# A change to a kernel

A Trainium2 kernel in Tile. Each change is traced through the code before it is run; then its result is given, and at the end why.

## The inputs

From the reference program:

~~~python
D_MODEL = 1024
BATCH = 1
SEQ = 512
DEPTH = 2
D_MIX = D_MODEL
N_MIXERS = 4
D_GROUP = D_MIX // N_MIXERS
HEAD_DIM = 64
N_HEADS = D_GROUP // HEAD_DIM
CONF_KERNEL = 31
SHORT_KERNEL = 3
POOL_WINDOWS = (2, 4, 8, 16)
POOL_GROUP = D_GROUP // len(POOL_WINDOWS)
CHUNK = 128
D_FF = 2816
N_IN_PIECES = 8
D_IN = N_IN_PIECES * D_GROUP
FFN_RESIDUAL = 0.5
EPS = 1e-6
kernel_name = "hybrid_macaron_parallel_conv_pool_gmlp"
_first_inputs = setup_inputs
_narrow_inputs = setup_inputs
~~~

The reference program's inputs, by name, type and shape:

~~~text
x: float32 [1, 512, 1024]
ffn1_norm: float32 [2, 1024]
ffn1_w1: float32 [2, 1024, 2816]
ffn1_w3: float32 [2, 1024, 2816]
ffn1_w2: float32 [2, 2816, 1024]
mix_norm: float32 [2, 1024]
w_in: float32 [2, 1024, 2048]
conf_conv_w: float32 [2, 31, 256]
conf_conv_b: float32 [2, 256]
conf_ln_g: float32 [2, 256]
conf_ln_b: float32 [2, 256]
sconv_w: float32 [2, 3, 256]
pool_w: float32 [2, 4, 64, 64]
pool_scale: float32 [2, 256]
gmlp_ln_g: float32 [2, 256]
gmlp_ln_b: float32 [2, 256]
gmlp_w_s: float32 [2, 4, 128, 128]
gmlp_b_s: float32 [2, 4, 128]
w_out: float32 [2, 1024, 1024]
ffn2_norm: float32 [2, 1024]
ffn2_w1: float32 [2, 1024, 2816]
ffn2_w3: float32 [2, 1024, 2816]
ffn2_w2: float32 [2, 2816, 1024]
final_norm: float32 [1024]
~~~

## The kernel

This version passes the check below.

~~~python
from contextlib import ExitStack
import numpy as np
import concourse.bass as bass
import concourse.tile as tile
from concourse import mybir
from concourse._compat import with_exitstack
from concourse.masks import make_identity
F32 = mybir.dt.float32
F32R = mybir.dt.float32r
AF = mybir.ActivationFunctionType
ALU = mybir.AluOpType
P = 128
T = 512
D = 1024
KD = D // P
DFF = 2816
KF = DFF // P
KH = KF // 2
DEPTH = 2
EPS = 1e-6
TAPS = 31
NB = T // P
WARM = 40
SUB = [(0, 2), (2, 2), (4, 2), (6, 2), (8, 2), (10, 1)]
MIX_ORDER = (4, 5, 2, 3, 6, 7)
C_CW = 0
C_CB = C_CW + 2 * TAPS
C_CG = C_CB + 2
C_CBB = C_CG + 2
C_SW = C_CBB + 2
C_PS = C_SW + 6
C_LAYER = C_PS + 2
C_IW = DEPTH * C_LAYER
C_R16 = C_IW + 2
C_ALL = C_R16 + 32
@with_exitstack
def trunk(ctx: ExitStack, tc: tile.TileContext, x, par, gains, tab, w13, w2, wi, wg, wo, out):
    nc = tc.nc
    V, S, G, PE = nc.vector, nc.scalar, nc.gpsimd, nc.tensor
    const = ctx.enter_context(tc.tile_pool(name="const", bufs=1))
    acts = ctx.enter_context(tc.tile_pool(name="acts", bufs=1))
    wts = ctx.enter_context(tc.tile_pool(name="wts", bufs=4))
    tmp = ctx.enter_context(tc.tile_pool(name="tmp", bufs=2))
    small = ctx.enter_context(tc.tile_pool(name="small", bufs=2))
    psm = ctx.enter_context(tc.tile_pool(name="psm", bufs=8, space=bass.MemoryType.PSUM))
    mean_w = const.tile([P, P], F32, name="mean_w")
    V.memset(mean_w, 1.0 / 256.0)
    ones = const.tile([P, 4], F32, name="ones")
    V.memset(ones, 1.0)
    expo = const.tile([P, 4], F32, name="expo")
    V.memset(expo, -0.5)
    warm = const.tile([P, 4], F32, name="warm")
    S.activation(warm, ones, AF.Silu)
    xt = [acts.tile([P, D], F32, name=f"x{b}", tag=f"x{b}") for b in range(NB)]
    def load_gain(i):
        g = tmp.tile([P, D], F32, tag="gain", name=f"gain{i}", bufs=1)
        nc.sync.dma_start(g, gains[i])
        return g
    for b in (2, 3):
        nc.sync.dma_start(xt[b], x[b])
    first_gain = load_gain(0)
    ident = const.tile([P, P], F32, name="ident")
    make_identity(nc, ident)
    def bank(name, shape=(P, T)):
        return psm.tile(list(shape), F32, tag="ps", name=name)
    def load(src, shape, name):
        raw = wts.tile(list(shape), F32, tag="raw", name=f"raw_{name}", bufs=4)
        nc.sync.dma_start(raw, src)
        return raw
    def split_w(raw, shape, name, pool=None, tags=("whi", "wlo")):
        pool = pool or wts
        hi = pool.tile(list(shape), F32R, tag=tags[0], name=f"whi_{name}")
        S.copy(hi, raw)
        lo = pool.tile(list(shape), F32R, tag=tags[1], name=f"wlo_{name}")
        V.tensor_tensor(lo, raw, hi.bitcast(F32), ALU.subtract)
        return hi, lo
    def load_w(src, ncol, name):
        return split_w(load(src, (P, ncol), name), (P, ncol), name)
    def mm3(ps, sh, sl, mh, ml, first, last, more=False):
        PE.matmul(ps, sh, mh, start=first, stop=False, skip_group_check=more)
        PE.matmul(ps, sh, ml, start=False, stop=False, skip_group_check=more)
        PE.matmul(ps, sl, mh, start=False, stop=last, skip_group_check=more)
    def rsqrt(v, n, name):
        y = small.tile([P, n], F32, tag=f"ry{n}", name=f"ry_{name}")
        G.tensor_tensor(y, v, expo[:, 0:n], ALU.pow)
        return y
    class Norm:
        def __init__(self, name, index):
            self.name, self.index = name, index
            self.ss, self.xn = {}, {}
            self.gain = None
            self.hi = self.lo = None
        def square(self, b, c):
            with tc.high_priority(offset=400):
                if b not in self.ss:
                    self.ss[b] = small.tile([P, 2], F32, tag="ss", name=f"ss_{self.name}{b}", bufs=4)
                sq = tmp.tile([P, T], F32, tag="sq", name=f"sq_{self.name}{b}{c}", bufs=1)
                S.activation(
                    sq, xt[b][:, c * T : (c + 1) * T], AF.Square, scale=1.0 / 32.0,
                    accum_out=self.ss[b][:, c : c + 1],
                )
        def scale(self, b):
            with tc.high_priority(offset=400):
                if self.gain is None:
                    self.gain = first_gain if self.index == 0 else load_gain(self.index)
                v = small.tile([P, 1], F32, tag="nv", name=f"nv_{self.name}{b}", bufs=4)
                ss = self.ss[b]
                V.tensor_scalar(v, ss[:, 0:1], ss[:, 1:2], EPS, ALU.add, ALU.add)
                y = rsqrt(v, 1, f"{self.name}{b}")
                xn = tmp.tile([P, D], F32, tag="xn", name=f"xn_{self.name}{b}")
                V.scalar_tensor_tensor(xn, xt[b], y, self.gain, ALU.mult, ALU.mult)
                self.xn[b] = xn
        def turn(self, b):
            with tc.high_priority(offset=400):
                if self.hi is None:
                    self.hi = [acts.tile([P, 4, T], F32R, tag=f"gh{q}", name=f"gh{q}_{self.name}") for q in range(2)]
                    self.lo = [acts.tile([P, 4, T], F32R, tag=f"gl{q}", name=f"gl{q}_{self.name}") for q in range(2)]
                s = slice(b * P, (b + 1) * P)
                for q in range(2):
                    ps = bank(f"pt_{self.name}{b}{q}", (P, 4, P))
                    for k in range(4):
                        c = (4 * q + k) * P
                        PE.transpose(ps[:, k], self.xn[b][:, c : c + P], ident)
                    S.copy(self.hi[q][:, :, s], ps)
                    V.tensor_tensor(self.lo[q][:, :, s], ps, self.hi[q][:, :, s].bitcast(F32), ALU.subtract)
        def h(self, k):
            return self.hi[k // 4][:, k % 4]
        def l(self, k):
            return self.lo[k // 4][:, k % 4]
        def last(self, b):
            self.scale(b)
            nc.sync.dma_start(out[b], self.xn[b])
    HALF = (slice(0, 256), slice(256, 512))
    def up(f, nrm, turns, name):
        a = [
            [acts.tile([P, n, T], F32, tag=f"a{h}{j}", name=f"a{h}{j}_{name}") for j, (_, n) in enumerate(SUB)]
            for h in range(2)
        ]
        s1, s2 = [], []
        def sums(j):
            n = SUB[j][1]
            a11, a21 = a[0][j][:, :, HALF[0]], a[0][j][:, :, HALF[1]]
            a22 = a[1][j][:, :, HALF[1]]
            t1 = acts.tile([P, n, 256], F32, tag=f"S{j}", name=f"s1_{name}{j}")
            V.tensor_tensor(t1, a21, a22, ALU.subtract)
            t2 = acts.tile([P, n, 256], F32, tag=f"U{j}", name=f"s2_{name}{j}")
            V.tensor_tensor(t2, t1, a11, ALU.subtract)
            V.tensor_tensor(a21, a11, a21, ALU.subtract)
            s1.append(t1)
            s2.append(t2)
        def out_of(p1, p3, h, j, i, k):
            sg = tmp.tile([P, T], F32, tag="sg", name=f"sg_{name}{k}", bufs=2)
            S.activation(sg, p1, AF.Silu)
            V.tensor_tensor(a[h][j][:, i], p3, sg, ALU.mult)
        order = [(h, j, i) for j, (_, n) in enumerate(SUB) for h in range(2) for i in range(n)]
        heads = []
        for h, j, i in order[:2]:
            k = h * KH + SUB[j][0] + i
            ps = [bank(f"p{e}_{name}{k}") for e in (1, 3)]
            w = [load_w(w13[f, k, e], D, f"{name}{'ab'[e]}{k}") for e in range(2)]
            heads.append((h, j, i, k, ps, w))
        for r in (1, 0):
            for _, _, _, _, ps, w in heads:
                for e in range(2):
                    for k in range(KD):
                        c = slice(k * P, (k + 1) * P)
                        mm3(
                            ps[e][:, HALF[r]], w[e][0][:, c], w[e][1][:, c],
                            nrm.h(k)[:, HALF[r]], nrm.l(k)[:, HALF[r]], k == 0, k == KD - 1,
                        )
            if r == 1:
                turns()
        for h, j, i, k, ps, _ in heads:
            out_of(ps[0], ps[1], h, j, i, k)
        for h, j, i in order[2:]:
            kf = h * KH + SUB[j][0] + i
            ps = []
            for e in range(2):
                w = load_w(w13[f, kf, e], D, f"{name}{'ab'[e]}{kf}")
                p = bank(f"p{2 * e + 1}_{name}{kf}")
                for k in range(KD):
                    c = slice(k * P, (k + 1) * P)
                    mm3(p, w[0][:, c], w[1][:, c], nrm.h(k), nrm.l(k), k == 0, k == KD - 1)
                ps.append(p)
            out_of(ps[0], ps[1], h, j, i, kf)
            if h == 1 and i == SUB[j][1] - 1:
                sums(j)
        return a, s1, s2
    def down(f, a, s1, s2, nxt, name, end=False):
        tt = [acts.tile([P, 4, T], F32, tag=("gh0", "gh1", "gl0")[q], name=f"tt{q}_{name}") for q in range(3)]
        def tview(j):
            n = SUB[j][1]
            return tt[j // 2][:, (j % 2) * 2 : (j % 2) * 2 + n]
        def piece(r, c, j, m):
            k, n = SUB[j]
            return load(w2[f, r, c, :, k : k + n], (P, n, T), f"{name}{m}{j}")
        def wsplit(raw, j, m):
            return split_w(raw, (P, SUB[j][1], T), f"{name}{m}{j}")
        def asplit(src, j, m):
            n = SUB[j][1]
            hi = acts.tile([P, n, 256], F32R, tag="ah", name=f"ah_{name}{m}{j}", bufs=6)
            S.copy(hi, src)
            lo = acts.tile([P, n, 256], F32R, tag="al", name=f"al_{name}{m}{j}", bufs=6)
            V.tensor_tensor(lo, src, hi.bitcast(F32), ALU.subtract)
            return hi, lo
        def product(banks, j, av, wv, more=False, tiles=(0, 1)):
            n = SUB[j][1]
            for t in tiles:
                ts = slice(t * P, (t + 1) * P)
                for i in range(n):
                    mm3(
                        banks[t], av[0][:, i, ts], av[1][:, i, ts], wv[0][:, i], wv[1][:, i],
                        not more and j == 0 and i == 0, j == len(SUB) - 1 and i == n - 1, more,
                    )
        def add(r, c, t, ps, sign):
            b = 2 * r + t
            xs = xt[b][:, c * T : (c + 1) * T]
            with tc.high_priority(offset=400):
                V.scalar_tensor_tensor(xs, ps, 0.5 * sign, xs, ALU.mult, ALU.add)
        def quarter(r, h, j):
            return a[h][j][:, :, HALF[r]]
        J = range(len(SUB))
        Z = [bank(f"pz{t}_{name}") for t in range(2)]
        X = [bank(f"px{t}_{name}") for t in range(2)]
        for j in J:
            b11 = piece(0, 0, j, "a")
            av, wv = asplit(quarter(0, 0, j), j, "a"), wsplit(b11, j, "a")
            product(X, j, av, wv)
            b12 = piece(0, 1, j, "b")
            V.tensor_tensor(tview(j), b11, b12, ALU.add)
            av, wv = asplit(s1[j], j, "b"), wsplit(tview(j), j, "b")
            product(Z, j, av, wv)
        for t in range(2):
            add(0, 0, t, X[t], 1)
            add(1, 1, t, Z[t], 1)
        Q = [bank(f"pq{t}_{name}") for t in range(2)]
        for j in J:
            b12, b22 = piece(0, 1, j, "c"), piece(1, 1, j, "d")
            V.tensor_tensor(b12, b12, b22, ALU.add)
            av, wv = asplit(quarter(1, 0, j), j, "c"), wsplit(b12, j, "c")
            product(Q, j, av, wv)
            V.tensor_tensor(tview(j), tview(j), b22, ALU.add)
            av, wv = asplit(s2[j], j, "d"), wsplit(tview(j), j, "d")
            product(X, j, av, wv, True)
        for t in range(2):
            add(1, 1, t, Q[t], -1)
            add(0, 1, t, X[t], -1)
            add(1, 0, t, X[t], 1)
            add(1, 1, t, X[t], -1)
            nxt.square(2 + t, 1)
        W = [bank(f"pw{t}_{name}") for t in range(2)]
        for j in J:
            b21 = piece(1, 0, j, "e")
            av, wv = asplit(quarter(0, 1, j), j, "e"), wsplit(b21, j, "e")
            V.tensor_tensor(s2[j], s2[j], quarter(0, 1, j), ALU.add)
            product(W, j, av, wv)
            V.tensor_tensor(tview(j), tview(j), b21, ALU.add)
            av, wv = asplit(quarter(1, 1, j), j, "f"), wsplit(tview(j), j, "f")
            product(Q, j, av, wv, True)
        for t in range(2):
            add(1, 0, t, Q[t], 1)
            nxt.square(2 + t, 0)
            if end:
                nxt.last(2 + t)
            else:
                nxt.scale(2 + t)
        for t in range(2):
            add(0, 0, t, W[t], 1)
            nxt.square(t, 0)
        held = []
        for j in J:
            b22 = piece(1, 1, j, "g")
            av, wv = asplit(s2[j], j, "g"), wsplit(b22, j, "g")
            if j < 4:
                product(Z, j, av, wv, True)
            else:
                held.append((j, av, wv))
            if j == 3 and not end:
                for t in range(2):
                    nxt.turn(2 + t)
        for t in range(2):
            for j, av, wv in held:
                product(Z, j, av, wv, True, (t,))
            add(0, 1, t, Z[t], 1)
            nxt.square(t, 1)
            if end:
                nxt.last(t)
            else:
                nxt.scale(t)
    def ffn(f, nrm, nxt, name, turns, end=False):
        down(f, *up(f, nrm, turns, name), nxt, name, end)
    class Scratch:
        def __init__(self, nm):
            self.nm = nm
            self.f32 = [f"S{j}" for j in range(5)] + [f"U{j}" for j in range(5)] + ["ah"] * 6 + ["al"] * 6
            self.pairs = {F32: ["a13", "a14"], F32R: [f"a0{j}" for j in range(5)] + [f"a1{j}" for j in range(3)]}
            self.half = {F32: None, F32R: None}
        def __call__(self, name, dt=F32, shape=(P, T)):
            if dt == F32 and self.f32:
                tag = self.f32.pop(0)
                return acts.tile(list(shape), F32, tag=tag, name=name, bufs=6 if tag in ("ah", "al") else 1)
            if self.half[dt] is None:
                pair = acts.tile([P, 2, T], dt, tag=self.pairs[dt].pop(0), name=f"pair_{name}")
                self.half[dt] = pair[:, 1]
                flat = pair[:, 0]
            else:
                flat = self.half[dt]
                self.half[dt] = None
            if len(shape) == 3:
                flat = flat.rearrange("p (a b) -> p a b", a=shape[1])
            return flat
    def mixers(l, nrm, nxt, turns):
        base = l * C_LAYER
        nm = f"L{l}"
        scratch = Scratch(nm)
        def col(c):
            return pt[:, c : c + 1]
        tg, tw, tp = (scratch(f"tab{i}_{nm}") for i in range(3))
        ws = scratch(f"ws_{nm}", shape=(P, 4, P))
        for i, t in enumerate((tg, tw, tp)):
            nc.sync.dma_start(t, tab[l, i])
        G.affine_select(
            ws, tw.rearrange("p (h t) -> p h t", t=P),
            pattern=[[0, 4], [1, P]], compare_op=ALU.is_ge, fill=0.0, base=0, channel_multiplier=-1,
        )
        def proj_w(mt):
            return load_w(wi[l, mt], D, f"{nm}i{mt}")
        def proj_mm(p, w, c=slice(0, T)):
            for k in range(KD):
                ks = slice(k * P, (k + 1) * P)
                mm3(p[:, c], w[0][:, ks], w[1][:, ks], nrm.h(k)[:, c], nrm.l(k)[:, c], k == 0, k == KD - 1)
        def proj(mt):
            w = proj_w(mt)
            p = bank(f"pi_{nm}{mt}")
            proj_mm(p, w)
            return p
        wgt = load_w(wg[l, :, 0:D], D, f"{nm}g0"), load_w(wg[l, :, D : 2 * D], D, f"{nm}g1")
        vn = [None, None]
        def values(bp):
            pv = bank(f"pgv_{nm}{bp}", (P, 2, 256))
            for bb in range(2):
                b = 2 * bp + bb
                bs = slice(b * P, (b + 1) * P)
                for k in range(KD):
                    w = wgt[k // 4]
                    c = slice((k % 4) * 256, (k % 4 + 1) * 256)
                    mm3(pv[:, bb, :], nrm.h(k)[:, bs], nrm.l(k)[:, bs], w[0][:, c], w[1][:, c], k == 0, k == KD - 1)
            vt = scratch(f"gv_{nm}{bp}", shape=(P, 2, 256))
            st = small.tile([P, 2, 6], F32, tag="bst", name=f"bst_{nm}{bp}")
            mv = small.tile([P, 2, 2], F32, tag="bmv", name=f"bmv_{nm}{bp}")
            var = small.tile([P, 2], F32, tag="bva", name=f"bva_{nm}{bp}")
            for bb in range(2):
                V.bn_stats(st[:, bb], pv[:, bb])
                V.bn_aggr(mv[:, bb], st[:, bb])
            V.tensor_scalar_add(var, mv[:, :, 1], EPS)
            rs = rsqrt(var, 2, f"gl_{nm}{bp}")
            V.scalar_tensor_tensor(var, mv[:, :, 0], -1.0, rs, ALU.mult, ALU.mult)
            for bb in range(2):
                S.activation(
                    vt[:, bb], pv[:, bb], AF.Identity, bias=var[:, bb : bb + 1], scale=rs[:, bb : bb + 1]
                )
            V.tensor_tensor(vt, vt, tg[:, None, 0:256].broadcast_to([P, 2, 256]), ALU.mult)
            V.tensor_tensor(vt, vt, tg[:, None, 256:512].broadcast_to([P, 2, 256]), ALU.add)
            vn[bp] = vt
        ya = []
        def gated(j, pg, pv):
            g = scratch(f"cg_{nm}{j}")
            S.activation(g, pg, AF.Sigmoid)
            v = scratch(f"cv_{nm}{j}")
            V.tensor_tensor(v, pv, g, ALU.mult)
            ya.append((v, g))
        values(1)
        wgate, wval = proj_w(2), proj_w(0)
        pg, pv = bank(f"pi_{nm}2"), bank(f"pi_{nm}0")
        proj_mm(pg, wgate, HALF[1])
        proj_mm(pv, wval, HALF[1])
        turns()
        proj_mm(pg, wgate, HALF[0])
        proj_mm(pv, wval, HALF[0])
        gated(0, pg, pv)
        pg = proj(3)
        gated(1, pg, proj(1))
        values(0)
        mix = {}
        def pool(j):
            pp = proj(10 + j)
            xp = scratch(f"px_{nm}{j}")
            S.copy(xp, pp)
            bufs = [scratch(f"pw_{nm}{j}{i}") for i in range(2)]
            cur = xp
            for i, w in enumerate((1, 2) if j == 0 else (1, 2, 4, 8)):
                nx = bufs[i % 2]
                if i < (1 if j == 0 else 3):
                    S.copy(nx[:, 0:w], cur[:, 0:w])
                    V.tensor_tensor(nx[:, w:], cur[:, w:], cur[:, : T - w], ALU.add)
                else:
                    S.copy(nx[0:64], cur[0:64])
                    S.copy(nx[64:P, 0:w], cur[64:P, 0:w])
                    V.tensor_tensor(nx[64:P, w:], cur[64:P, w:], cur[64:P, : T - w], ALU.add)
                cur = nx
            d = bufs[0]
            n = slice(0, 16)
            V.tensor_tensor(d[:, n], cur[:, n], pt[:, C_R16 + 16 * j : C_R16 + 16 * j + 16], ALU.mult)
            V.tensor_tensor(d[:, n], d[:, n], xp[:, n], ALU.subtract)
            V.scalar_tensor_tensor(d[:, 16:], cur[:, 16:], col(C_IW + j), xp[:, 16:], ALU.mult, ALU.subtract)
            return d
        def pooled(j, d):
            py = bank(f"py_{nm}{j}")
            PE.matmul(py, tp[:, 256 + j * P : 256 + (j + 1) * P], d, start=True, stop=True)
            hi = scratch(f"yc_{nm}{j}h", F32R)
            S.activation(hi, py, AF.Copy, scale=col(base + C_PS + j))
            lo = scratch(f"yc_{nm}{j}l", F32R)
            V.scalar_tensor_tensor(lo, py, col(base + C_PS + j), hi.bitcast(F32), ALU.mult, ALU.subtract)
            mix[4 + j] = hi, lo
        def split2(t, name):
            hi = scratch(f"{name}h", F32R)
            S.copy(hi, t)
            lo = scratch(f"{name}l", F32R)
            V.tensor_tensor(lo, t, hi.bitcast(F32), ALU.subtract)
            return hi, lo
        def sconv(j, between):
            pc = proj(6 + j)
            c = scratch(f"sc_{nm}{j}")
            S.copy(c, pc)
            px = proj(8 + j)
            between()
            V.tensor_tensor(c, px, c, ALU.mult)
            acc = scratch(f"sa_{nm}{j}")
            for kk in range(3):
                cw = col(base + C_SW + j * 3 + 2 - kk)
                if kk == 0:
                    S.activation(acc, c, AF.Copy, scale=cw)
                else:
                    V.scalar_tensor_tensor(
                        acc[:, kk:], c[:, : T - kk], cw, acc[:, kk:], ALU.mult, ALU.add
                    )
            pb = proj(4 + j)
            V.tensor_tensor(acc, pb, acc, ALU.mult)
            mix[2 + j] = split2(acc, f"yb_{nm}{j}")
        def gating(j):
            pu = proj(12 + j)
            u = scratch(f"gu_{nm}{j}")
            S.copy(u, pu)
            pm = bank(f"pm_{nm}{j}")
            for b in range(NB):
                for hh in range(2):
                    h = 2 * j + hh
                    PE.matmul(
                        pm[hh * 64 : (hh + 1) * 64, b * P : (b + 1) * P],
                        vn[b // 2][:, b % 2, h * 64 : (h + 1) * 64],
                        ws[:, h, :],
                        start=True, stop=True,
                    )
            y = scratch(f"yd_{nm}{j}")
            V.tensor_tensor(
                y.rearrange("p (n t) -> p n t", t=P), pm.rearrange("p (n t) -> p n t", t=P),
                tp[:, None, j * P : (j + 1) * P].broadcast_to([P, NB, P]), ALU.add,
            )
            V.tensor_tensor(y, y, u, ALU.mult)
            mix[6 + j] = split2(y, f"yd_{nm}{j}")
        ds = [pool(j) for j in range(2)]
        for j in range(2):
            sconv(j, lambda: pooled(j, ds[j]))
        for j in range(2):
            gating(j)
        wr, pw = {}, {}
        def fetch(c):
            for i in range(3):
                src = wo[l, c, :, 2 * i : 2 * i + 2]
                raw = load(src, (P, 2, T), f"{nm}o{c}{i}")
                wr[c, i] = split_w(raw, (P, 2, T), f"{nm}o{c}{i}")
        def part(b, c):
            pw[b, c] = bank(f"po_{nm}{b}{c}")
            bs = slice(b * P, (b + 1) * P)
            for i in range(3):
                for e in range(2):
                    hi, lo = mix[MIX_ORDER[2 * i + e]]
                    mm3(
                        pw[b, c], hi[:, bs], lo[:, bs], wr[c, i][0][:, e], wr[c, i][1][:, e],
                        i == 0 and e == 0, False,
                    )
        fetch(0)
        for kk in range(TAPS):
            for j in range(2):
                v, acc = ya[j]
                cw = col(base + C_CW + j * TAPS + TAPS - 1 - kk)
                if kk == 0:
                    S.activation(acc, v, AF.Identity, bias=col(base + C_CB + j), scale=cw)
                else:
                    V.scalar_tensor_tensor(acc[:, kk:], v[:, : T - kk], cw, acc[:, kk:], ALU.mult, ALU.add)
        part(2, 0)
        part(3, 0)
        pmn = bank(f"pmn_{nm}")
        for j in range(2):
            PE.matmul(pmn, mean_w, ya[j][1], start=(j == 0), stop=(j == 1))
        part(0, 0)
        part(1, 0)
        for j in range(2):
            V.tensor_tensor(ya[j][1], ya[j][1], pmn, ALU.subtract)
            S.activation(ya[j][0], ya[j][1], AF.Square)
        pst = bank(f"pst_{nm}")
        for b in range(NB):
            for j in range(2):
                PE.matmul(
                    pst[:, b : b + 1], ya[j][0][:, b * P : (b + 1) * P], ones[:, 0:1],
                    start=(j == 0), stop=(j == 1),
                )
        fetch(1)
        part(2, 1)
        v4 = small.tile([P, NB], F32, tag="rv4", name=f"rv_{nm}")
        V.tensor_scalar(v4, pst[:, 0:NB], 1.0 / 256.0, EPS, ALU.mult, ALU.add)
        rc = rsqrt(v4, NB, f"cl_{nm}")
        pr = bank(f"pr_{nm}")
        for b in range(NB):
            PE.transpose(pr[:, b * P : (b + 1) * P], rc[:, b : b + 1].broadcast_to([P, P]), ident)
        part(3, 1)
        for j in range(2):
            y, sg = ya[j][1], ya[j][0]
            g, b = col(base + C_CG + j), col(base + C_CBB + j)
            V.tensor_tensor(y, y, pr, ALU.mult)
            S.activation(sg, y, AF.Sigmoid, bias=b, scale=g)
            V.tensor_scalar(y, y, g, b, ALU.mult, ALU.add)
            V.tensor_tensor(y, y, sg, ALU.mult)
            mix[j] = split2(y, f"ya_{nm}{j}")
        wa = []
        for c in range(2):
            raw = load(wo[l, c, :, 6:8], (P, 2, T), f"{nm}oa{c}")
            wa.append(split_w(raw, (P, 2, T), f"{nm}oa{c}", acts, (f"gh{c}", f"gl{c}")))
        part(0, 1)
        part(1, 1)
        for b in (2, 3, 0, 1):
            bs = slice(b * P, (b + 1) * P)
            for c in range(2):
                for e in range(2):
                    hi, lo = mix[e]
                    mm3(pw[b, c], hi[:, bs], lo[:, bs], wa[c][0][:, e], wa[c][1][:, e], False, e == 1)
                with tc.high_priority(offset=400):
                    xs = xt[b][:, c * T : (c + 1) * T]
                    V.tensor_tensor(xs, pw[b, c], xs, ALU.add)
                nxt.square(b, c)
            nxt.scale(b)
        for b in (2, 3):
            nxt.turn(b)
    ctx.enter_context(tc.manual_schedule(engines={mybir.EngineType.PE}))
    pd = bank("pd")
    for i in range(WARM):
        PE.matmul(pd[:, 0:P], mean_w, mean_w, start=True, stop=True)
    nrm = Norm("n0", 0)
    for b in (2, 3):
        for c in range(2):
            nrm.square(b, c)
        nrm.scale(b)
    for b in (0, 1):
        nc.sync.dma_start(xt[b], x[b])
    for b in (0, 1):
        for c in range(2):
            nrm.square(b, c)
        nrm.scale(b)
    pt = const.tile([P, C_ALL], F32, name="pt")
    nc.sync.dma_start(pt, par)
    for b in (2, 3):
        nrm.turn(b)
    for l in range(DEPTH):
        def turns(nrm=nrm):
            for b in (0, 1):
                nrm.turn(b)
        nx = Norm(f"m{l}", 3 * l + 1)
        ffn(2 * l, nrm, nx, f"f{l}a", turns)
        nrm = nx
        def turns(nrm=nrm):
            for b in (0, 1):
                nrm.turn(b)
        nx = Norm(f"b{l}", 3 * l + 2)
        mixers(l, nrm, nx, turns)
        nrm = nx
        def turns(nrm=nrm):
            for b in (0, 1):
                nrm.turn(b)
        nx = Norm(f"a{l + 1}", 3 * l + 3)
        ffn(2 * l + 1, nrm, nx, f"f{l}b", turns, end=l + 1 == DEPTH)
        nrm = nx
def _lay_out(a):
    f = {k: np.asarray(v) for k, v in a.items()}
    L = DEPTH
    def cols(v):
        return v.reshape(-1, P).T
    par = np.zeros((P, C_ALL), np.float32)
    tab = np.zeros((L, 3, P, T), np.float32)
    for l in range(L):
        b = l * C_LAYER
        par[:, b + C_CW : b + C_CW + 2 * TAPS] = (
            f["conf_conv_w"][l].reshape(TAPS, 2, P).transpose(2, 1, 0).reshape(P, -1)
        )
        par[:, b + C_CB : b + C_CB + 2] = cols(f["conf_conv_b"][l])
        par[:, b + C_CG : b + C_CG + 2] = cols(f["conf_ln_g"][l])
        par[:, b + C_CBB : b + C_CBB + 2] = cols(f["conf_ln_b"][l])
        par[:, b + C_SW : b + C_SW + 6] = (
            f["sconv_w"][l].reshape(3, 2, P).transpose(2, 1, 0).reshape(P, -1)
        )
        par[:, b + C_PS : b + C_PS + 2] = cols(f["pool_scale"][l])
        tab[l, 0, :, 0:256] = f["gmlp_ln_g"][l][None]
        tab[l, 0, :, 256:512] = f["gmlp_ln_b"][l][None]
        tab[l, 2, :, 0:256] = (
            np.repeat(f["gmlp_b_s"][l], 64, axis=0).reshape(2, P, P).transpose(1, 0, 2).reshape(P, -1)
        )
        tab[l, 1] = f["gmlp_w_s"][l].transpose(2, 0, 1).reshape(P, -1)
        pw = tab[l, 2, :, 256:512].reshape(P, 2, P)
        for g in range(4):
            r = slice((g % 2) * 64, (g % 2) * 64 + 64)
            pw[r, g // 2, r] = f["pool_w"][l, g]
    for j, (wa, wb) in enumerate(((2, 4), (8, 16))):
        for r, w in ((slice(0, 64), wa), (slice(64, P), wb)):
            par[r, C_IW + j] = 1.0 / w
            par[r, C_R16 + 16 * j : C_R16 + 16 * j + 16] = 1.0 / np.minimum(np.arange(1, 17), w)
    def up(w):
        return w.reshape(KD, P, KF, P).transpose(2, 1, 0, 3).reshape(KF, P, D)
    def tiles(w, m):
        k = w.shape[0] // P
        return w.reshape(k, P, m, P).transpose(2, 1, 0, 3).reshape(m, P, k * P)
    norms, w13, w2 = [], [], []
    for l in range(L):
        norms += [f["ffn1_norm"][l], f["mix_norm"][l], f["ffn2_norm"][l]]
        for n in ("ffn1", "ffn2"):
            w13.append(np.stack([up(f[f"{n}_w1"][l]), up(f[f"{n}_w3"][l])], axis=1))
            w2.append(f[f"{n}_w2"][l].reshape(2, KH, P, 2, T).transpose(0, 3, 2, 1, 4))
    norms.append(f["final_norm"])
    gains = np.stack([np.broadcast_to(v, (P, D)) for v in norms])
    wi = np.stack([tiles(f["w_in"][l][:, : 14 * P], 14) for l in range(L)])
    wg = np.stack(
        [f["w_in"][l][:, 14 * P :].reshape(KD, P, 256).transpose(1, 0, 2).reshape(P, -1) for l in range(L)]
    )
    wt = np.stack([f["w_out"][l].reshape(KD, P, 2, T).transpose(2, 1, 0, 3) for l in range(L)])
    wo = wt[:, :, :, list(MIX_ORDER) + [0, 1]]
    c = np.ascontiguousarray
    return {
        "x": c(f["x"].reshape(NB, P, D)), "par": par, "gains": c(gains), "tab": tab,
        "w13": c(np.stack(w13)), "w2": c(np.stack(w2)), "wi": c(wi), "wg": c(wg), "wo": c(wo),
    }
def kernel(**inputs):
    import concourse.bacc as bacc
    from concourse.bass_utils import run_bass_kernel_spmd
    arrays = _lay_out(inputs)
    nc = bacc.Bacc("TRN2", target_bir_lowering=False, num_devices=1)
    args = [
        nc.dram_tensor(n, a.shape, mybir.dt.from_np(a.dtype), kind="ExternalInput").ap()
        for n, a in arrays.items()
    ]
    args.append(nc.dram_tensor("out", (NB, P, D), F32, kind="ExternalOutput").ap())
    with tile.TileContext(nc) as tc:
        trunk(tc, *args)
    r = run_bass_kernel_spmd(nc, [arrays], core_ids=[0])
    return np.ascontiguousarray(r.results[0]["out"].reshape(1, T, D))
~~~

## The check

Each version is built for the chip and then run in the instruction-level simulator with its race detector on. The run must end, and the outputs must be finite and agree with the reference within bounds. A version can fail by a data race, a semaphore race, a deadlock, NaN or inf, wrong values, a read of memory that it has not written, or a refusal by the build. The simulator fills memory that was never written with NaN and refuses most reads of bytes that still belong to an earlier tile. Tile gives a tile its slot at its first write; tiles of one tag take their slots in the order in which the code first writes them, while other ready work may be reordered; a deadlock over slots is found when the kernel is built.

## Change 1, to the kernel above

~~~diff
--- before.py
+++ after.py
@@ -39,7 +39,7 @@
     V, S, G, PE = nc.vector, nc.scalar, nc.gpsimd, nc.tensor
     const = ctx.enter_context(tc.tile_pool(name="const", bufs=1))
     acts = ctx.enter_context(tc.tile_pool(name="acts", bufs=1))
-    wts = ctx.enter_context(tc.tile_pool(name="wts", bufs=4))
+    wts = ctx.enter_context(tc.tile_pool(name="wts", bufs=3))
     tmp = ctx.enter_context(tc.tile_pool(name="tmp", bufs=2))
     small = ctx.enter_context(tc.tile_pool(name="small", bufs=2))
     psm = ctx.enter_context(tc.tile_pool(name="psm", bufs=8, space=bass.MemoryType.PSUM))
@@ -64,7 +64,7 @@
     def bank(name, shape=(P, T)):
         return psm.tile(list(shape), F32, tag="ps", name=name)
     def load(src, shape, name):
-        raw = wts.tile(list(shape), F32, tag="raw", name=f"raw_{name}", bufs=4)
+        raw = wts.tile(list(shape), F32, tag="raw", name=f"raw_{name}", bufs=5)
         nc.sync.dma_start(raw, src)
         return raw
     def split_w(raw, shape, name, pool=None, tags=("whi", "wlo")):
@@ -87,9 +87,11 @@
     class Norm:
         def __init__(self, name, index):
             self.name, self.index = name, index
+            self.quarters = index % 3 != 1
             self.ss, self.xn = {}, {}
             self.gain = None
-            self.hi = self.lo = None
+            self.op = {}
+            self.t = {}
         def square(self, b, c):
             with tc.high_priority(offset=400):
                 if b not in self.ss:
@@ -110,23 +112,75 @@
                 xn = tmp.tile([P, D], F32, tag="xn", name=f"xn_{self.name}{b}")
                 V.scalar_tensor_tensor(xn, xt[b], y, self.gain, ALU.mult, ALU.mult)
                 self.xn[b] = xn
+        def turned(self, b, q):
+            ps = bank(f"pt_{self.name}{b}{q}", (P, 4, P))
+            for k in range(4):
+                c = (4 * q + k) * P
+                PE.transpose(ps[:, k], self.xn[b][:, c : c + P], ident)
+            return ps
+        def operand(self, key, tag):
+            t = acts.tile([P, 2, 4, 256], F32R, tag=tag, name=f"{key}_{self.name}")
+            self.op[key] = t[:, 0], t[:, 1]
+            return self.op[key]
+        def sum_tile(self, key, j):
+            self.t[key] = acts.tile([P, 4, 256], F32, tag=f"SU{j}", name=f"{key}f_{self.name}")
+            return self.t[key]
         def turn(self, b):
+            if not self.quarters:
+                with tc.high_priority(offset=400):
+                    if "h0" not in self.op:
+                        for q in range(2):
+                            for e, p in enumerate("hl"):
+                                self.op[f"{p}{q}"] = acts.tile(
+                                    [P, 4, T], F32R, tag=f"q{2 * q + e}", name=f"g{p}{q}_{self.name}"
+                                )
+                    s = slice(b * P, (b + 1) * P)
+                    for q in range(2):
+                        ps = self.turned(b, q)
+                        hi, lo = self.op[f"h{q}"], self.op[f"l{q}"]
+                        S.copy(hi[:, :, s], ps)
+                        V.tensor_tensor(lo[:, :, s], ps, hi[:, :, s].bitcast(F32), ALU.subtract)
+                return
+            r = b // 2
+            s = slice(b % 2 * P, (b % 2 + 1) * P)
+            n = f"B{{}}{r + 1}"
+            if n.format(1) not in self.op:
+                if r == 1:
+                    self.operand("B12", "q3")
+                    self.operand("B22", "q2")
+                    self.sum_tile("B12", 0)
+                    self.sum_tile("B22", 1)
+                else:
+                    self.operand("B11", "q0")
+                    self.operand("B21", "q4")
+                    self.sum_tile("T4", 3)
+            ps = []
             with tc.high_priority(offset=400):
-                if self.hi is None:
-                    self.hi = [acts.tile([P, 4, T], F32R, tag=f"gh{q}", name=f"gh{q}_{self.name}") for q in range(2)]
-                    self.lo = [acts.tile([P, 4, T], F32R, tag=f"gl{q}", name=f"gl{q}_{self.name}") for q in range(2)]
-                s = slice(b * P, (b + 1) * P)
                 for q in range(2):
-                    ps = bank(f"pt_{self.name}{b}{q}", (P, 4, P))
-                    for k in range(4):
-                        c = (4 * q + k) * P
-                        PE.transpose(ps[:, k], self.xn[b][:, c : c + P], ident)
-                    S.copy(self.hi[q][:, :, s], ps)
-                    V.tensor_tensor(self.lo[q][:, :, s], ps, self.hi[q][:, :, s].bitcast(F32), ALU.subtract)
+                    ps.append(self.turned(b, q))
+                    hi, lo = self.op[n.format(q + 1)]
+                    S.copy(hi[:, :, s], ps[q])
+                    V.tensor_tensor(lo[:, :, s], ps[q], hi[:, :, s].bitcast(F32), ALU.subtract)
+            t = self.t
+            if r == 1:
+                S.copy(t["B12"][:, :, s], ps[0])
+                S.copy(t["B22"][:, :, s], ps[1])
+            else:
+                t1, t2, t4 = t["B12"][:, :, s], t["B22"][:, :, s], t["T4"][:, :, s]
+                V.tensor_tensor(t1, ps[0], t1, ALU.subtract)
+                V.scalar_tensor_tensor(t2, t1, -1.0, t2, ALU.mult, ALU.subtract)
+                V.scalar_tensor_tensor(t4, t2, -1.0, ps[1], ALU.mult, ALU.subtract)
+        def third(self):
+            V.tensor_tensor(self.sum_tile("T3", 2), self.t["B22"], self.t["B12"], ALU.subtract)
+            self.split("T3", "T3", "q6")
+        def split(self, key, of, tag):
+            hi, lo = self.operand(key, tag)
+            S.copy(hi, self.t[of])
+            V.tensor_tensor(lo, self.t[of], hi.bitcast(F32), ALU.subtract)
         def h(self, k):
-            return self.hi[k // 4][:, k % 4]
+            return self.op[f"h{k // 4}"][:, k % 4]
         def l(self, k):
-            return self.lo[k // 4][:, k % 4]
+            return self.op[f"l{k // 4}"][:, k % 4]
         def last(self, b):
             self.scale(b)
             nc.sync.dma_start(out[b], self.xn[b])
@@ -136,71 +190,129 @@
             [acts.tile([P, n, T], F32, tag=f"a{h}{j}", name=f"a{h}{j}_{name}") for j, (_, n) in enumerate(SUB)]
             for h in range(2)
         ]
-        s1, s2 = [], []
+        s1, s2 = {}, {}
         def sums(j):
             n = SUB[j][1]
             a11, a21 = a[0][j][:, :, HALF[0]], a[0][j][:, :, HALF[1]]
             a22 = a[1][j][:, :, HALF[1]]
-            t1 = acts.tile([P, n, 256], F32, tag=f"S{j}", name=f"s1_{name}{j}")
-            V.tensor_tensor(t1, a21, a22, ALU.subtract)
-            t2 = acts.tile([P, n, 256], F32, tag=f"U{j}", name=f"s2_{name}{j}")
-            V.tensor_tensor(t2, t1, a11, ALU.subtract)
+            t = acts.tile([P, 2, n, 256], F32, tag=f"SU{j}", name=f"s_{name}{j}")
+            s1[j], s2[j] = t[:, 0], t[:, 1]
+            V.tensor_tensor(s1[j], a21, a22, ALU.subtract)
+            V.tensor_tensor(s2[j], s1[j], a11, ALU.subtract)
             V.tensor_tensor(a21, a11, a21, ALU.subtract)
-            s1.append(t1)
-            s2.append(t2)
-        def out_of(p1, p3, h, j, i, k):
-            sg = tmp.tile([P, T], F32, tag="sg", name=f"sg_{name}{k}", bufs=2)
-            S.activation(sg, p1, AF.Silu)
-            V.tensor_tensor(a[h][j][:, i], p3, sg, ALU.mult)
-        order = [(h, j, i) for j, (_, n) in enumerate(SUB) for h in range(2) for i in range(n)]
-        heads = []
-        for h, j, i in order[:2]:
-            k = h * KH + SUB[j][0] + i
-            ps = [bank(f"p{e}_{name}{k}") for e in (1, 3)]
-            w = [load_w(w13[f, k, e], D, f"{name}{'ab'[e]}{k}") for e in range(2)]
-            heads.append((h, j, i, k, ps, w))
+        W = (P, 2, 4, P)
+        def quarters(i):
+            return {
+                (m, k): load(w13[f, i, m, k], W, f"{name}{i}{m}{k}") for m in range(2) for k in range(2)
+            }
+        i = KH - 1
+        raw = quarters(i)
+        w = {}
+        for n, (m, k) in enumerate(((0, 0), (0, 1), (1, 0), (1, 1))):
+            hi = wts.tile(list(W), F32R, tag="whi" if n < 3 else "sum", name=f"whi_{name}{i}{m}{k}", bufs=3 if n < 3 else 1)
+            S.copy(hi, raw[m, k])
+            lo = wts.tile(list(W), F32R, tag="wlo" if n < 3 else "raw", name=f"wlo_{name}{i}{m}{k}", bufs=3 if n < 3 else 5)
+            V.tensor_tensor(lo, raw[m, k], hi.bitcast(F32), ALU.subtract)
+            w[m, k] = hi, lo
+        ps = {(m, e): bank(f"p{2 * e + 1}_{name}{i}{m}") for m in range(2) for e in range(2)}
         for r in (1, 0):
-            for _, _, _, _, ps, w in heads:
+            for m in range(2):
                 for e in range(2):
                     for k in range(KD):
-                        c = slice(k * P, (k + 1) * P)
+                        hi, lo = w[m, k // 4]
+                        g = nrm.op[f"B{k // 4 + 1}{r + 1}"]
                         mm3(
-                            ps[e][:, HALF[r]], w[e][0][:, c], w[e][1][:, c],
-                            nrm.h(k)[:, HALF[r]], nrm.l(k)[:, HALF[r]], k == 0, k == KD - 1,
+                            ps[m, e][:, HALF[r]], hi[:, e, k % 4], lo[:, e, k % 4],
+                            g[0][:, k % 4], g[1][:, k % 4], k == 0, k == KD - 1,
                         )
             if r == 1:
+                nrm.third()
                 turns()
-        for h, j, i, k, ps, _ in heads:
-            out_of(ps[0], ps[1], h, j, i, k)
-        for h, j, i in order[2:]:
-            kf = h * KH + SUB[j][0] + i
-            ps = []
+        for m in range(2):
+            sg = tmp.tile([P, T], F32, tag="sg", name=f"sg_{name}{i}{m}", bufs=1)
+            S.activation(sg, ps[m, 0], AF.Silu)
+            V.tensor_tensor(a[m][-1][:, 0], ps[m, 1], sg, ALU.mult)
+        sums(len(SUB) - 1)
+        nrm.split("T2", "B22", "q1")
+        nrm.split("T1", "B12", "q5")
+        nrm.split("T4", "T4", "q3")
+        def product(p, wv, key, first, last):
+            hi, lo = wv
+            g = nrm.op[key]
             for e in range(2):
-                w = load_w(w13[f, kf, e], D, f"{name}{'ab'[e]}{kf}")
-                p = bank(f"p{2 * e + 1}_{name}{kf}")
-                for k in range(KD):
-                    c = slice(k * P, (k + 1) * P)
-                    mm3(p, w[0][:, c], w[1][:, c], nrm.h(k), nrm.l(k), k == 0, k == KD - 1)
-                ps.append(p)
-            out_of(ps[0], ps[1], h, j, i, kf)
-            if h == 1 and i == SUB[j][1] - 1:
+                for k in range(4):
+                    mm3(
+                        p[:, e], hi[:, e, k], lo[:, e, k], g[0][:, k], g[1][:, k],
+                        first and e == 0 and k == 0, last and k == 3, not first or e == 1,
+                    )
+        def gate(sg, p1, p3, to, sign):
+            S.activation(sg, p1, AF.Silu, scale=sign)
+            if sign > 0:
+                V.tensor_tensor(to, p3, sg, ALU.mult)
+            else:
+                V.scalar_tensor_tensor(to, p3, sign, sg, ALU.mult, ALU.mult)
+        for i in range(KH - 1):
+            j, jj = i // 2, i % 2
+            to = {(m, r): a[m][j][:, jj, HALF[r]] for m in range(2) for r in range(2)}
+            raw = quarters(i)
+            a11, a12, a21, a22 = (raw[m, k] for m in range(2) for k in range(2))
+            nm = f"{name}{i}"
+            def sw(t, m):
+                return split_w(t, W, f"{nm}{m}")
+            X, Wb, Z = (bank(f"p{x}_{nm}", (P, 2, 256)) for x in "xwz")
+            sn = tmp.tile([P, 2, 2, 256], F32, tag="xn", name=f"sn_{nm}")
+            s5 = tmp.tile([P, 2, 256], F32, tag="sq", name=f"s5_{nm}", bufs=1)
+            product(X, sw(a11, "a"), "B11", True, True)
+            S.copy(sn[:, 0], X)
+            p1 = wts.tile(list(W), F32, tag="sum", name=f"sum_{nm}", bufs=1)
+            V.tensor_tensor(p1, a21, a22, ALU.add)
+            product(Wb, sw(a12, "b"), "B21", True, True)
+            V.tensor_tensor(a21, a11, a21, ALU.add)
+            V.tensor_tensor(a11, p1, a11, ALU.add)
+            product(X, sw(a11, "c"), "T2", False, True)
+            V.tensor_tensor(a12, a11, a12, ALU.add)
+            S.copy(sn[:, 1], X)
+            V.tensor_tensor(sn[:, 0], Wb, sn[:, 0], ALU.add)
+            gate(sn[:, 0, 0], sn[:, 0, 0], sn[:, 0, 1], to[0, 0], 1.0)
+            product(Z, sw(p1, "d"), "T1", True, True)
+            S.copy(s5, Z)
+            product(X, sw(a21, "e"), "T3", False, True)
+            V.tensor_tensor(s5, X, s5, ALU.add)
+            gate(s5[:, 0], s5[:, 0], s5[:, 1], to[1, 1], -1.0)
+            product(Z, sw(a12, "f"), "B22", False, True)
+            V.tensor_tensor(sn[:, 1], Z, sn[:, 1], ALU.add)
+            gate(sn[:, 1, 0], sn[:, 1, 0], sn[:, 1, 1], to[0, 1], 1.0)
+            product(X, sw(a22, "g"), "T4", False, True)
+            sg = tmp.tile([P, 256], F32, tag="sg", name=f"sg_{nm}", bufs=1)
+            gate(sg, X[:, 0], X[:, 1], to[1, 0], -1.0)
+            if jj == 1:
                 sums(j)
         return a, s1, s2
     def down(f, a, s1, s2, nxt, name, end=False):
-        tt = [acts.tile([P, 4, T], F32, tag=("gh0", "gh1", "gl0")[q], name=f"tt{q}_{name}") for q in range(3)]
+        tt = [acts.tile([P, 4, T], F32, tag=f"q{q}", name=f"tt{q}_{name}") for q in range(3)]
         def tview(j):
             n = SUB[j][1]
             return tt[j // 2][:, (j % 2) * 2 : (j % 2) * 2 + n]
+        def add_on(j, r, c):
+            k, n = SUB[j]
+            G.dma_start(tview(j), w2[f, r, c, :, k : k + n], accum_op=ALU.add)
         def piece(r, c, j, m):
             k, n = SUB[j]
             return load(w2[f, r, c, :, k : k + n], (P, n, T), f"{name}{m}{j}")
         def wsplit(raw, j, m):
             return split_w(raw, (P, SUB[j][1], T), f"{name}{m}{j}")
+        made = []
         def asplit(src, j, m):
             n = SUB[j][1]
-            hi = acts.tile([P, n, 256], F32R, tag="ah", name=f"ah_{name}{m}{j}", bufs=6)
+            if len(made) % 2 == 0:
+                tag = f"q{4 + len(made) // 2 % 3}"
+                t = acts.tile([P, 2, 2, 2 * 256], F32R, tag=tag, name=f"as_{name}{m}{j}")
+            else:
+                t = made[-1]
+            e = len(made) % 2
+            made.append(t)
+            hi, lo = (t[:, e, x, : n * 256].rearrange("p (n t) -> p n t", n=n) for x in range(2))
             S.copy(hi, src)
-            lo = acts.tile([P, n, 256], F32R, tag="al", name=f"al_{name}{m}{j}", bufs=6)
             V.tensor_tensor(lo, src, hi.bitcast(F32), ALU.subtract)
             return hi, lo
         def product(banks, j, av, wv, more=False, tiles=(0, 1)):
@@ -239,7 +351,7 @@
             V.tensor_tensor(b12, b12, b22, ALU.add)
             av, wv = asplit(quarter(1, 0, j), j, "c"), wsplit(b12, j, "c")
             product(Q, j, av, wv)
-            V.tensor_tensor(tview(j), tview(j), b22, ALU.add)
+            add_on(j, 1, 1)
             av, wv = asplit(s2[j], j, "d"), wsplit(tview(j), j, "d")
             product(X, j, av, wv, True)
         for t in range(2):
@@ -254,7 +366,7 @@
             av, wv = asplit(quarter(0, 1, j), j, "e"), wsplit(b21, j, "e")
             V.tensor_tensor(s2[j], s2[j], quarter(0, 1, j), ALU.add)
             product(W, j, av, wv)
-            V.tensor_tensor(tview(j), tview(j), b21, ALU.add)
+            add_on(j, 1, 0)
             av, wv = asplit(quarter(1, 1, j), j, "f"), wsplit(tview(j), j, "f")
             product(Q, j, av, wv, True)
         for t in range(2):
@@ -292,20 +404,19 @@
     class Scratch:
         def __init__(self, nm):
             self.nm = nm
-            self.f32 = [f"S{j}" for j in range(5)] + [f"U{j}" for j in range(5)] + ["ah"] * 6 + ["al"] * 6
-            self.pairs = {F32: ["a13", "a14"], F32R: [f"a0{j}" for j in range(5)] + [f"a1{j}" for j in range(3)]}
-            self.half = {F32: None, F32R: None}
+            self.free = {
+                F32: [(f"SU{j}", 2) for j in range(5)] + [("SU5", 1), ("a05", 1), ("a15", 1)]
+                + [(f"a{h}{j}", 2) for j in range(3) for h in range(2)],
+                F32R: [("q4", 4), ("q5", 4), ("q6", 4), ("a03", 2), ("a13", 2)],
+            }
+            self.left = {F32: [], F32R: []}
         def __call__(self, name, dt=F32, shape=(P, T)):
-            if dt == F32 and self.f32:
-                tag = self.f32.pop(0)
-                return acts.tile(list(shape), F32, tag=tag, name=name, bufs=6 if tag in ("ah", "al") else 1)
-            if self.half[dt] is None:
-                pair = acts.tile([P, 2, T], dt, tag=self.pairs[dt].pop(0), name=f"pair_{name}")
-                self.half[dt] = pair[:, 1]
-                flat = pair[:, 0]
-            else:
-                flat = self.half[dt]
-                self.half[dt] = None
+            left = self.left[dt]
+            if not left:
+                tag, n = self.free[dt].pop(0)
+                t = acts.tile([P, n, T], dt, tag=tag, name=f"scr_{name}")
+                left.extend(t[:, i] for i in range(n))
+            flat = left.pop(0)
             if len(shape) == 3:
                 flat = flat.rearrange("p (a b) -> p a b", a=shape[1])
             return flat
@@ -334,7 +445,10 @@
             p = bank(f"pi_{nm}{mt}")
             proj_mm(p, w)
             return p
-        wgt = load_w(wg[l, :, 0:D], D, f"{nm}g0"), load_w(wg[l, :, D : 2 * D], D, f"{nm}g1")
+        wgt = []
+        for i, home in enumerate(((acts, ("a04", "a14")), (None, ("whi", "wlo")))):
+            raw = load(wg[l, :, i * D : (i + 1) * D], (P, D), f"{nm}g{i}")
+            wgt.append(split_w(raw, (P, D), f"{nm}g{i}", *home))
         vn = [None, None]
         def values(bp):
             pv = bank(f"pgv_{nm}{bp}", (P, 2, 256))
@@ -525,7 +639,7 @@
         wa = []
         for c in range(2):
             raw = load(wo[l, c, :, 6:8], (P, 2, T), f"{nm}oa{c}")
-            wa.append(split_w(raw, (P, 2, T), f"{nm}oa{c}", acts, (f"gh{c}", f"gl{c}")))
+            wa.append(split_w(raw, (P, 2, T), f"{nm}oa{c}", acts, (f"q{2 * c}", f"q{2 * c + 1}")))
         part(0, 1)
         part(1, 1)
         for b in (2, 3, 0, 1):
@@ -613,7 +727,7 @@
             par[r, C_IW + j] = 1.0 / w
             par[r, C_R16 + 16 * j : C_R16 + 16 * j + 16] = 1.0 / np.minimum(np.arange(1, 17), w)
     def up(w):
-        return w.reshape(KD, P, KF, P).transpose(2, 1, 0, 3).reshape(KF, P, D)
+        return w.reshape(2, 4, P, 2, KH, P).transpose(4, 3, 0, 2, 1, 5)
     def tiles(w, m):
         k = w.shape[0] // P
         return w.reshape(k, P, m, P).transpose(2, 1, 0, 3).reshape(m, P, k * P)
@@ -621,7 +735,7 @@
     for l in range(L):
         norms += [f["ffn1_norm"][l], f["mix_norm"][l], f["ffn2_norm"][l]]
         for n in ("ffn1", "ffn2"):
-            w13.append(np.stack([up(f[f"{n}_w1"][l]), up(f[f"{n}_w3"][l])], axis=1))
+            w13.append(np.stack([up(f[f"{n}_w1"][l]), up(f[f"{n}_w3"][l])], axis=4))
             w2.append(f[f"{n}_w2"][l].reshape(2, KH, P, 2, T).transpose(0, 3, 2, 1, 4))
     norms.append(f["final_norm"])
     gains = np.stack([np.broadcast_to(v, (P, D)) for v in norms])
~~~

### Trace

1. Hunks, in order.
- `wts` default 4→3; `raw` 4→5.
- `Norm`: FFN norms (index 0, 2, 3, 5) keep quarters `B11`..`B22` and sums in `q0`-`q6`, `SU0`-`SU3`; mixer norms keep h/l in `q0`-`q3`.
- `up`: `SU{j}` pairs; head at i=10; seven products per i on banks X, Wb, Z; tags `sum`, `sq`, `sg` (bufs 1) and `xn`.
- `down`: `tt` in `q0`-`q2`; `asplit` rotates `q4`-`q6`; two adds become GpSimd accumulating DMAs.
- `Scratch`: new tag lists.
- `wgt[0]` in `a04`/`a14`; `wa` in `q0`-`q3`.
- Host layout of `w13`.

2. Layout. `reshape(2,4,P,2,KH,P)` is (kh,k4,p,m,i,q); the transpose gives (i,m,kh,p,k4,q); the stack at axis 4 gives (i,m,kh,p,e,k4,q). So `w13[f,i,m,k]` is (P,2,4,P) = `W`. The feature tile is m·11+i, stored at `a[m][i//2][:, i%2]`, and i=10 at `a[m][-1][:,0]`. That matches h·KH+SUB[j][0]+i in `down`.

3. Operands. `n.format(q+1)` names Bk,r: k the D-half, r the token half. Turns of b=2,3 copy both column slices of `t["B12"]`, `t["B22"]`. `third` reads them before `turns()`: T3=B22−B12. Turns of b=0,1 give T1=B11−B12, T2=B12−B11−B22, T4=B11−B12+B22−B21, both slices each. The three splits come after. Each VectorE instruction takes at most one PSUM input.

4. Algebra, with original weights. X1=a11·B11, Wb=a12·B21, and their sum is C11.
X2=X1+(a11+a21+a22)T2; Z1=(a21+a22)T1; X3=X2+(a11+a21)T3. `a21 = a11+a21` is traced before `a11` is overwritten, and `p1` before `a21`.
- X3+Z1: a11→0, a21→−B12, a22→−B22, so −C22; `gate` with sign −1 gives silu(C)·C3.
- Z2=Z1+(a11+a12+a21+a22)B22. Z2+X2: a11→B12, a12→B22, a21 and a22→0, so C12.
- X4=X3+a22·T4: a11→0, a21→−B11, a22→−B21, so −C21, sign −1.
All four destinations in `to` agree.

5. Do the written-bits survive two halves in one bank? X is [P,2,256] fp32, one 2 KiB bank. `first and e == 0 and k == 0` sets start once. The Trainium skill, "PSUM — Partial Sum Buffer", states that this clears the bits of the whole bank and that a later matmul without the flag overwrites where the bit is clear. So e=1, k=0 overwrites columns 256-511 and sets their bits. Products c, e, g and f carry no start and add. The page warns against a second start while a group is open; X, Wb and Z each get one. In the head, the r=0 start clears half 1, which is complete and only read afterwards. The copies `sn[:,0]`, `sn[:,1]`, `s5` sit between products as tracked reads of the same tile.

6. PSUM slots. Head: 4 banks, plus turn(0) and turn(1) at 2 each, makes 8. The readers of `ps` in a turn read, beside it, only SBUF tiles already written. The loop takes 3 per i, all released inside i.

7. `wts` slots in the head. Four raws take 4 of 5 `raw` slots, the n=3 `lo` takes the fifth, three `whi`/`wlo` and `sum` hold the rest. Nothing further is needed until r=0 ends. In the loop, i=0 finds four raws released by the head splits; its `p1` waits on the head matmuls, traced earlier. At i=5 and i=9 the four raws are released within the trip (a22 last, at "g"), and each split is freed by its own product. No wait points forward.

8. Mixer weights with 3 slots. `wgt[1]` holds one until `values(0)`; `wgate` and `wval` take the other two; `proj(3)` follows their HALF[0] matmuls. `fetch(0)` takes 3; `fetch(1)` needs them back after `part(1, 0)`, traced before it. `wa` lives in `acts`. Peak 3 of 3.

9. Single-slot tags in `up`. T4's split into `q3` needs B12 released, whose readers are the r=1 head matmuls. `q1`, `q5`, `q6`, `q0`, `q4` last held `wa`, mixer scratch, `tt` or `asplit` tiles, all read before `up`. `sums(0..3)` reuse `SU0`-`SU3` after the splits. `sn` takes `xn`, which has two slots, after the turns of b=0,1.

10. Single-slot tags in `down`. `tt` needs B11, T2, B22 released, which the end of `up` does. `asplit` runs 12+12+12+6=42 times: tile 0 in `q4` holds calls 0,1, tile 3 reuses `q4` after their products. The held calls 40,41 share tile 20, tag `q{4+20%3}`=`q6`, whose predecessor (calls 34,35) is consumed. For n=1, `: n * 256` is both written and read. `nxt.turn` at j=3 takes `q2`, `q3` (and `q0`, `q1` for mixer norms): `tt` was last read in the third loop. It takes `SU0`, `SU1`, last read at j=0,1 of this loop. After the mixers the turn follows all `wa` matmuls.

11. Scratch counts. F32 demand: 4 tables, 2 values, 4 gated, 6 pool, 4 sconv, 4 gating = 24; supply 10+3+12=25. F32R demand 4+4+4+4=16; supply 12+4=16. So `pop` never runs dry, and as `a04`/`a14` are in neither list, no tag is taken by both scratch and `wgt[0]`.

12. Space in bytes per partition. acts: x 16384, q 7×8192=57344, a 45056, SU 22528 = 141312. wts: 20480+12288+12288+4096=49152. tmp: 4096+2048+8192+2048=16384. const about 1888, small about 768. Total 209504, under about 212992 (208 KiB) and 2048 below the passing version.

13. Accumulating DMA. The Trainium skill, "DMA: Bandwidth & Descriptors", allows accumulate only from GpSimd, which `G.dma_start` is; both sides are fp32, [P,n,512], each element named once. It warns that nothing holds the bytes during the accumulate. `tview(j)` is first written by `V.tensor_tensor(tview(j), b11, b12, ALU.add)`. Before each `add_on` stand the reads of an earlier `wsplit(tview(j))`, after it another `wsplit`; all name the tile `tt`, whose waits Tile generates. The sources (1,1) and (1,0) equal the old `b22` and `b21`. How the builder treats `accum_op` is not among the printed lines. GpSimd's neighbours are the `pow` ops, on other tiles.

14. Weighing. The algebra, layout, slots, counts and space all close. The riskiest new accesses are the startless e=1 matmuls, whose written bits are settled by the single start at `first and e == 0 and k == 0`, and the accumulating DMA, closed by the tracked write and reads of `tview(j)` around it. The added sums stay in fp32 with hi/lo splits, so the extra rounding should be small. What remains is a build refusal or race report on the new DMA form. The version is expected to pass.

Verdict before the run: it passes the check (chance of passing: 76 in 100).

### Result

The version passed the check. It also gave the right result on a Trainium2 chip.

## Why change 1 passed

A near version deadlocked:

~~~text
DeadlockException: Deadlock detected!
Tile gain2_4837 (needed by I-4838, InstDMACopy from kernel.py::57) is waiting for a slot of tag 'gain' of pool 'tmp' (bufs=1); all of that tag's slots are held by gain1_3576.
Tile as_f0ag4_3717 (needed by I-3718, InstTensorCopy from kernel.py::319) is waiting for a slot of tag 'q2' of pool 'acts' (bufs=1); all of that tag's slots are held by gh1_m0_3685.
Tile whi_L0g1_3782 (needed by I-3783, InstTensorCopy from kernel.py::73) is waiting for a slot of tag 'whi' of pool 'wts' (bufs=3); all of that tag's slots are held by whi_L0g0_3776, whi_f0ag4_3720, whi_f0ag5_3728.
[cut]
~~~

From that version to this one (the hunks that bear on the fault; 5 others are left out):

~~~diff
--- before.py
+++ after.py
@@ -302,19 +302,15 @@
         def wsplit(raw, j, m):
             return split_w(raw, (P, SUB[j][1], T), f"{name}{m}{j}")
-        pairs = []
+        made = []
         def asplit(src, j, m):
             n = SUB[j][1]
-            if len(pairs) % 2 == 0:
-                t = acts.tile(
-                    [P, 2, 2, 2 * 256], F32R, tag=("q2", "q4", "q5", "q6")[len(pairs) // 2 % 4],
-                    name=f"as_{name}{m}{j}",
-                )
-                pairs.extend([t[:, 0], t[:, 1]])
-                t = pairs[-2]
-                pairs.append(None)
+            if len(made) % 2 == 0:
+                tag = f"q{4 + len(made) // 2 % 3}"
+                t = acts.tile([P, 2, 2, 2 * 256], F32R, tag=tag, name=f"as_{name}{m}{j}")
             else:
-                pairs.pop()
-                t = pairs[-1]
-            hi, lo = (t[:, e, : n * 256].rearrange("p (n t) -> p n t", n=n) for e in range(2))
+                t = made[-1]
+            e = len(made) % 2
+            made.append(t)
+            hi, lo = (t[:, e, x, : n * 256].rearrange("p (n t) -> p n t", n=n) for x in range(2))
             S.copy(hi, src)
             V.tensor_tensor(lo, src, hi.bitcast(F32), ALU.subtract)
@@ -411,6 +407,6 @@
             self.free = {
                 F32: [(f"SU{j}", 2) for j in range(5)] + [("SU5", 1), ("a05", 1), ("a15", 1)]
-                + [(f"a{h}{j}", 2) for j in range(4) for h in range(2)],
-                F32R: [("q4", 4), ("q5", 4), ("q6", 4), ("a04", 2), ("a14", 2)],
+                + [(f"a{h}{j}", 2) for j in range(3) for h in range(2)],
+                F32R: [("q4", 4), ("q5", 4), ("q6", 4), ("a03", 2), ("a13", 2)],
             }
             self.left = {F32: [], F32R: []}
@@ -450,5 +446,8 @@
             proj_mm(p, w)
             return p
-        wgt = load_w(wg[l, :, 0:D], D, f"{nm}g0"), load_w(wg[l, :, D : 2 * D], D, f"{nm}g1")
+        wgt = []
+        for i, home in enumerate(((acts, ("a04", "a14")), (None, ("whi", "wlo")))):
+            raw = load(wg[l, :, i * D : (i + 1) * D], (P, D), f"{nm}g{i}")
+            wgt.append(split_w(raw, (P, D), f"{nm}g{i}", *home))
         vn = [None, None]
         def values(bp):
~~~

The tightest place is the count of single-slot and three-slot tags. A tile gets its slot at its first write, as the check states, and keeps it until its last access; the message names the holders.

`q2`: in the near version `asplit` rotated over `("q2", "q4", "q5", "q6")`. `nxt.turn(2 + t)` at `j == 3` writes `gh1_m0`, tag `q{2 * q + e}` = `q2`, which is last read in the mixers. `as_f0ag4` then wants `q2`, and its products must add into `xt[0]`, `xt[1]` before the mixers can finish reading `gh1_m0`. That is a cycle. Here `tag = f"q{4 + len(made) // 2 % 3}"` keeps `asplit` on `q4`-`q6`, apart from the `q0`-`q3` that this turn takes; call 40 lands on `q6`.

`whi`: the message shows `whi_L0g1` behind `whi_f0ag4` and `whi_f0ag5`, which likely stall on that same cycle. The hunk is still needed: with both `wg` halves in `whi` until `values(0)`, plus `wgate` and `wval` live across `turns()`, four tiles want three slots (not run alone). The old kernel had `bufs=4`. Placing `wgt[0]` in `("a04", "a14")` brings the peak to three. The `gain` line is downstream, and the message is cut.

The trace in hindsight. The forecast was right. Steps 10 and 8 decided it: held calls 40, 41 on `q6` while the turn at j=3 takes `q0`-`q3`, and "Peak 3 of 3" for `whi`. These are the places the near version's message names. Step 12's const, small and 208 KiB figures are approximate, though the three large pools recount to 141312, 49152 and 16384 as given. Step 13 rested on unprinted builder handling of `accum_op`. The build, the simulator run and the chip run settle that doubt, the space margin and the rounding of the added sums.

To carry over. When buffers are folded onto shared `bufs=1` tags or a pool's `bufs` is lowered, check each tag for a tile written early but read only in a later phase, and for a `bufs=1` tag confirm that no tile needed to reach that phase takes the same tag in between. Count the tiles of a multi-slot tag that are live at once.
